# Reordering the GELU, LRU-output and attention-softmax steps among the weight-panel splits on the Scalar and Vector engines

A Trainium2 kernel in raw Bass, reviewed for correctness before it was run.

## The reference

~~~python
import math
import jax, jax.numpy as jnp
from jax import lax
import numpy as np
D_MODEL = 1024
BATCH = 1
SEQ = 256
DEPTH = 2
CHUNK = 64
N_HEADS = 16
N_KV_HEADS = 4
HEAD_DIM = 64
GROUP = N_HEADS // N_KV_HEADS
ATTN_WIDTH = N_HEADS * HEAD_DIM
KV_WIDTH = N_KV_HEADS * HEAD_DIM
WINDOW = 128
WINDOW_CHUNKS = WINDOW // CHUNK
ROPE_THETA = 10000.0
LRU_WIDTH = D_MODEL
LRU_BLOCKS = 16
LRU_BLOCK_DIM = LRU_WIDTH // LRU_BLOCKS
CONV_WIDTH = 4
LRU_C = 8.0
D_FF = ((8 * D_MODEL // 3 + 255) // 256) * 256
IN_WIDTH = 2 * LRU_WIDTH + ATTN_WIDTH + 2 * KV_WIDTH + 2 * D_MODEL
EPS = 1e-6
NEG_INF = -1e30
kernel_name = "hawk_swa_sink_parallel_hybrid"
def rmsnorm(x, g):
    xf = x.astype(jnp.float32)
    y = xf * lax.rsqrt(jnp.mean(xf * xf, axis=-1, keepdims=True) + EPS)
    return (y * g.astype(jnp.float32)).astype(x.dtype)
def rope_tables(positions):
    inv_freq = ROPE_THETA ** (-jnp.arange(0, HEAD_DIM, 2, dtype=jnp.float32) / HEAD_DIM)
    ang = positions.astype(jnp.float32)[..., None] * inv_freq
    return jnp.cos(ang)[:, :, None, :], jnp.sin(ang)[:, :, None, :]
def apply_rope(x, cos, sin):
    xf = x.astype(jnp.float32)
    x1, x2 = xf[..., : HEAD_DIM // 2], xf[..., HEAD_DIM // 2:]
    out = jnp.concatenate([x1 * cos - x2 * sin, x2 * cos + x1 * sin], axis=-1)
    return out.astype(x.dtype)
def _lin_rec_combine(c1, c2):
    a1, b1 = c1
    a2, b2 = c2
    return a1 * a2, a2 * b1 + b2
def rglru_branch(u, gate, conv_w, conv_b, w_a, b_a, w_x, b_x, lam):
    B, S, _ = u.shape
    upad = jnp.pad(u, ((0, 0), (CONV_WIDTH - 1, 0), (0, 0)))
    uc = conv_b
    for k in range(CONV_WIDTH):
        uc = uc + upad[:, k:k + S] * conv_w[k]
    ub = uc.reshape(B, S, LRU_BLOCKS, LRU_BLOCK_DIM)
    r = jax.nn.sigmoid(jnp.einsum("bsnd,nde->bsne", ub, w_a) + b_a).reshape(B, S, LRU_WIDTH)
    i = jax.nn.sigmoid(jnp.einsum("bsnd,nde->bsne", ub, w_x) + b_x).reshape(B, S, LRU_WIDTH)
    log_a = -LRU_C * r.astype(jnp.float32) * jax.nn.softplus(-lam.astype(jnp.float32))
    a = jnp.exp(log_a)
    mult = jnp.sqrt(-jnp.expm1(2.0 * log_a))
    b = mult * i.astype(jnp.float32) * uc.astype(jnp.float32)
    _, h = lax.associative_scan(_lin_rec_combine, (a, b), axis=1)
    return (h * jax.nn.gelu(gate.astype(jnp.float32))).astype(u.dtype)
def _band(t, n_chunks):
    B, S, H, D = t.shape
    pad = (WINDOW_CHUNKS - 1) * CHUNK
    tp = jnp.pad(t, ((0, 0), (pad, 0), (0, 0), (0, 0)))
    tp = tp.reshape(B, n_chunks + WINDOW_CHUNKS - 1, CHUNK, H, D)
    return jnp.concatenate([tp[:, j:j + n_chunks] for j in range(WINDOW_CHUNKS)], axis=2)
def swa_sink_attention(q, k, v, cos, sin, sinks):
    B, S, _ = q.shape
    nC = S // CHUNK
    q = apply_rope(q.reshape(B, S, N_HEADS, HEAD_DIM), cos, sin)
    k = apply_rope(k.reshape(B, S, N_KV_HEADS, HEAD_DIM), cos, sin)
    v = v.reshape(B, S, N_KV_HEADS, HEAD_DIM)
    qc = q.reshape(B, nC, CHUNK, N_KV_HEADS, GROUP, HEAD_DIM)
    k_band = _band(k, nC)
    v_band = _band(v, nC)
    K = WINDOW_CHUNKS * CHUNK
    key_chunk = (jnp.arange(nC)[:, None] - (WINDOW_CHUNKS - 1)
                 + (jnp.arange(K) // CHUNK)[None, :])
    valid = (key_chunk >= 0)[:, None, :]
    s = jnp.einsum("bcqhgd,bckhd->bhgcqk", qc, k_band).astype(jnp.float32)
    s = jnp.where(valid, s * (1.0 / math.sqrt(HEAD_DIM)), NEG_INF)
    sink = jnp.broadcast_to(sinks.astype(jnp.float32).reshape(N_KV_HEADS, GROUP, 1, 1, 1),
                            s.shape[:-1] + (1,))
    p = jax.nn.softmax(jnp.concatenate([s, sink], axis=-1), axis=-1)[..., :-1]
    o = jnp.einsum("bhgcqk,bckhd->bcqhgd", p.astype(v.dtype), v_band)
    return o.reshape(B, S, ATTN_WIDTH)
def setup_inputs(seed: int = 0) -> dict:
    key = jax.random.key(seed)
    ks = jax.random.split(key, 24)
    f32 = jnp.float32
    def nrm(k, shape, fan_in):
        return jax.random.normal(k, shape, f32) * (fan_in ** -0.5)
    def gain(k):
        return 1.0 + 0.02 * jax.random.normal(k, (DEPTH, D_MODEL), f32)
    x = jax.random.normal(ks[0], (BATCH, SEQ, D_MODEL), f32)
    start = jax.random.randint(ks[1], (BATCH,), 0, 1024, dtype=jnp.int32) * CHUNK
    positions = start[:, None] + jnp.arange(SEQ, dtype=jnp.int32)[None, :]
    a0 = jax.random.uniform(ks[2], (DEPTH, LRU_WIDTH), f32, 0.9, 0.999)
    u0 = a0 ** (1.0 / LRU_C)
    lru_lambda = jnp.log(u0) - jnp.log1p(-u0)
    return {
        "x": x,
        "positions": positions,
        "pre_mix_g": gain(ks[3]),
        "w_in": nrm(ks[4], (DEPTH, D_MODEL, IN_WIDTH), D_MODEL),
        "conv_w": nrm(ks[5], (DEPTH, CONV_WIDTH, LRU_WIDTH), CONV_WIDTH),
        "conv_b": 0.01 * jax.random.normal(ks[6], (DEPTH, LRU_WIDTH), f32),
        "lru_wa": nrm(ks[7], (DEPTH, LRU_BLOCKS, LRU_BLOCK_DIM, LRU_BLOCK_DIM), LRU_BLOCK_DIM),
        "lru_ba": 0.01 * jax.random.normal(ks[8], (DEPTH, LRU_BLOCKS, LRU_BLOCK_DIM), f32),
        "lru_wx": nrm(ks[9], (DEPTH, LRU_BLOCKS, LRU_BLOCK_DIM, LRU_BLOCK_DIM), LRU_BLOCK_DIM),
        "lru_bx": 0.01 * jax.random.normal(ks[10], (DEPTH, LRU_BLOCKS, LRU_BLOCK_DIM), f32),
        "lru_lambda": lru_lambda,
        "attn_sinks": 0.5 * jax.random.normal(ks[11], (DEPTH, N_HEADS), f32),
        "w_pa": nrm(ks[12], (DEPTH, LRU_WIDTH, D_MODEL), LRU_WIDTH),
        "w_pb": nrm(ks[13], (DEPTH, ATTN_WIDTH, D_MODEL), ATTN_WIDTH),
        "w_o": nrm(ks[14], (DEPTH, D_MODEL, D_MODEL), D_MODEL),
        "post_mix_g": gain(ks[15]),
        "pre_ffn_g": gain(ks[16]),
        "w_ffn_gate": nrm(ks[17], (DEPTH, D_MODEL, D_FF), D_MODEL),
        "w_ffn_up": nrm(ks[18], (DEPTH, D_MODEL, D_FF), D_MODEL),
        "w_ffn_down": nrm(ks[19], (DEPTH, D_FF, D_MODEL), D_FF),
        "post_ffn_g": gain(ks[20]),
    }
def reference(x, positions, pre_mix_g, w_in, conv_w, conv_b, lru_wa, lru_ba, lru_wx, lru_bx,
              lru_lambda, attn_sinks, w_pa, w_pb, w_o, post_mix_g, pre_ffn_g,
              w_ffn_gate, w_ffn_up, w_ffn_down, post_ffn_g):
    cos, sin = rope_tables(positions)
    s1 = LRU_WIDTH
    s2 = s1 + LRU_WIDTH
    s3 = s2 + ATTN_WIDTH
    s4 = s3 + KV_WIDTH
    s5 = s4 + KV_WIDTH
    s6 = s5 + D_MODEL
    for l in range(DEPTH):
        xn = rmsnorm(x, pre_mix_g[l])
        proj = xn @ w_in[l]
        u_lru = proj[..., :s1]
        g_lru = proj[..., s1:s2]
        q = proj[..., s2:s3]
        k = proj[..., s3:s4]
        v = proj[..., s4:s5]
        gate_a = jax.nn.sigmoid(proj[..., s5:s6])
        gate_b = jax.nn.sigmoid(proj[..., s6:])
        y_a = rglru_branch(u_lru, g_lru, conv_w[l], conv_b[l], lru_wa[l], lru_ba[l],
                           lru_wx[l], lru_bx[l], lru_lambda[l]) @ w_pa[l]
        y_b = swa_sink_attention(q, k, v, cos, sin, attn_sinks[l]) @ w_pb[l]
        mixed = (gate_a * y_a + gate_b * y_b) @ w_o[l]
        x = x + rmsnorm(mixed, post_mix_g[l])
        h = rmsnorm(x, pre_ffn_g[l])
        f = (jax.nn.silu(h @ w_ffn_gate[l]) * (h @ w_ffn_up[l])) @ w_ffn_down[l]
        x = x + rmsnorm(f, post_ffn_g[l])
    return x
_drawn_inputs = setup_inputs
def setup_inputs(seed=0):
    import zlib
    import numpy as np
    out = dict(_drawn_inputs(seed))
    spreads = {}
    factors = {'lru_ba': 23.346, 'lru_bx': 8.0, 'attn_sinks': 8.0, 'post_ffn_g': 3.559}
    for name, (base, spread) in spreads.items():
        noise = np.random.default_rng([zlib.crc32(name.encode()), seed]).standard_normal(out[name].shape)
        drawn = base * np.exp(spread * noise) if base else spread * noise
        out[name] = __import__('jax').numpy.asarray(drawn.astype(out[name].dtype))
    for name, factor in factors.items():
        out[name] = (out[name] * factor).astype(out[name].dtype)
    return out
~~~

## The kernel before

This version passed the check below.

Parts that the change does not touch are left out, as marked.

~~~python
from contextlib import ExitStack
import numpy as np
import concourse.bass as bass
from concourse import mybir
P = 128
F32 = mybir.dt.float32
F32R = mybir.dt.float32r
I32 = mybir.dt.int32
ALU = mybir.AluOpType
ACT = mybir.ActivationFunctionType
AX = mybir.AxisListType
HEAD_DIM = 64
CHUNK = 64
ROPE_THETA = 10000.0
LRU_C = 8.0
EPS = 1e-6
GELU_CUBE = 0.044715
GELU_SCALE = 0.7978845608028654
RAW = 3
RING = 4
PANEL = 2048
class Signal:
# ... lines 23 to 27 left out
def panel_plan(groups):
    plan = [("kv", 0), ("kv", 1), ("q0", 0), ("q0", 1)]
    plan += [("u", j) for j in range(4)] + [("q1", 0), ("q1", 1)]
    for name in ("gate_a", "gelu", "gate_b", "pa", "pb", "wo"):
        plan += [(name, j) for j in range(4)]
    for c in range(groups):
# ... lines 34 to 40 left out
def work_bank_uses(groups):
# ... lines 42 to 44 left out
    uses += [("gates", 2), ("gates", 3)] + [("gates", c) for c in range(4, 8)] + four("gate_a")
    uses += four("gelu") + four("gate_b")
    uses += [("pv", 0), ("pv", 1), ("pa", 0), ("pa", 1), ("pv", 2)]
    uses += [("pa", 2), ("pa", 3), ("pv", 3), ("pb", 0), ("pb", 1), ("pb", 2), ("turn_m", 0)]
# ... lines 49 to 54 left out
def trunk(nc, x, positions, pre_mix_g, w_in, conv_w, conv_b, lru_wa, lru_ba, lru_wx, lru_bx,
          lru_lambda, attn_sinks, w_pa, w_pb, w_o, post_mix_g, pre_ffn_g, w_ffn_gate, w_ffn_up,
          w_ffn_down, post_ffn_g, out):
    _, S, D = x.shape
    DEPTH = w_in.shape[0]
    NT = S // P
    KD = D // P
    GROUPS = w_ffn_gate.shape[2] // 512
    TAIL_COL = 512 * GROUPS
    NH = attn_sinks.shape[1]
    NC = S // CHUNK
    CW = conv_w.shape[1]
    assert (S, D, NT, KD, NH, NC, CW) == (256, 1024, 2, 8, 16, 4, 4)
    assert w_ffn_gate.shape[2] == TAIL_COL + 256
    PLAN = panel_plan(GROUPS)
    NPAN = len(PLAN)
    AT = {name: n for n, name in enumerate(PLAN)}
    COL_U, COL_G, COL_Q, COL_KV, COL_GA, COL_GB = 0, 1024, 2048, 3072, 3584, 4608
    with ExitStack() as ctx:
        def sb(name, shape, dt=F32):
            return ctx.enter_context(nc.sbuf_tensor(name, shape, dt))
        def sem(name):
            return ctx.enter_context(nc.semaphore(name))
# ... lines 78 to 82 left out
        XA = [sb(f"act_a_{s}", [P, KD, S], F32R) for s in ("hi", "lo")]
        XB = [sb(f"act_b_{s}", [P, KD, S], F32R) for s in ("hi", "lo")]
# ... lines 85 to 87 left out
        U = sb("lru_u", [P, KD, S + CW - 1])
        UC = sb("lru_uc", [P, KD, S])
        IG = sb("lru_i", [P, KD, S])
        AG = sb("lru_a", [P, KD, S])
        QTOK = sb("q_tok", [P, NT, D])
        KTOK = sb("k_tok", [P, NT, 4, P])
        VT = sb("v_tok", [P, NT, 256])
        VS = sb("v_shifted", [P, 256])
        QT = sb("q_feat", [P, KD, S])
        KT = sb("k_feat", [P, 4, S])
        GT = sb("temps", [P, 2, 512])
# ... lines 99 to 148 left out
        work = [ctx.enter_context(nc.psum_tensor(f"work_{b}", [P, 512], F32)) for b in range(4)]
        acc = ctx.enter_context(nc.psum_tensor("acc", [P, 4, 512], F32))
# ... lines 151 to 159 left out
        SPLIT_AT = {n: [m for m in range(RING, NPAN) if max(m - RING, BEFORE[m]) == n] for n in range(NPAN)}
# ... lines 161 to 190 left out
        g_sq = signal("gelu_square", 4)
        g_in = signal("gelu_inner", 4)
        g_th = signal("gelu_tanh", 4)
        g_read = signal("gelu_psum_read", 4)
# ... lines 195 to 206 left out
        o_hi_done = signal("o_hi_done", 4)
        o_done = signal("o_done", 4)
        ya_read = signal("ya_read", 4)
        yb_read = signal("yb_read", 4)
        m_done = signal("mixed_done", 4)
        m_turned = signal("mixed_turned", 4)
        m_hi_done = signal("mixed_hi_done", 4)
        m_lo_done = signal("mixed_lo_done", 4)
        tile0 = signal("first_tile_multiplied", 7)
        branch_read = signal("branch_psum_read", 4)
        x_done = signal("x_updated", 4)
        f_th = signal("silu_tanh", 2 * GROUPS + 2)
        f_gate = signal("silu_done", 2 * GROUPS + 2)
        f_up = signal("ffn_product_done", 2 * GROUPS + 2)
        f_turned = signal("ffn_turned", 2 * GROUPS + 1)
        f_hi_done = signal("ffn_hi_done", 2 * GROUPS + 1)
        f_done = signal("ffn_done", 2 * GROUPS + 1)
        x_loaded = [sem(f"x_loaded_{t}") for t in range(NT)]
        rows_loaded, pos_loaded, sinks_loaded, history_done = (
            sem(n) for n in ("rows_loaded", "pos_loaded", "sinks_loaded", "history_done"))
        cleared = signal("blockdiag_cleared", 2)
        ident_done, consts_done = (sem(n) for n in ("ident_done", "consts_done"))
        vec_turned, vec_copied, sines_ready, sines_done, exp_ready, exp_done = (
            sem(n) for n in ("vec_turned", "vec_copied", "sines_ready", "sines_done", "exp_ready", "exp_done"))
        dve_step, act_step, pool_step, stored = (
            sem(n) for n in ("dve_step", "act_step", "pool_step", "stored"))
        USES = work_bank_uses(GROUPS)
        USE = {name: n for n, name in enumerate(USES)}
        FREED_BY = {"xn": (xa_done, 0), "u": (u_done, 0), "gates": (gates_done, 0),
                    "gelu": (g_read, 0), "gate_a": (gate_th, 0), "gate_b": (gate_th, 4),
                    "pv": (o_done, 0), "pa": (ya_read, 0), "pb": (yb_read, 0), "turn_m": (m_lo_done, 0),
                    "h": (xa_done, 4), "fg": (f_gate, 0), "fu": (f_up, 0), "fgu": (f_up, 2 * GROUPS),
                    "turn_f": (f_done, 0)}
        def bank(name, n):
            if name == "turn":
                return acc[:, 2 + n % 2, :]
            return work[USE[name, n] % 4]
        def multiplied(name, c, t):
            first = {("kv", 0): 1, ("q0", 0): 2, ("pb", 1): 3, ("fg", 0): 5, ("fu", 0): 6}.get((name, c))
            if t == 0 and first:
                return tile0, first
            return panel_used, AT[name, 2 * c + 1] + 1
        NORM_ORDER = [2, 3, 4, 5, 6, 0, 7, 1]
        def for_layers(eng, layer):
            if DEPTH > 1:
                with eng.Fori(0, DEPTH - 1) as l:
                    layer(l, False)
            layer(DEPTH - 1, True)
        block = ctx.enter_context(nc.Block())
        @block.sync
        def _(sp):
            def load(l, n):
                name, j = PLAN[n]
                sig, slot = raw_loaded[n % RAW].sem, raw[:, n % RAW, :]
                if name == "fgu":
                    dst = slot.rearrange("p (k f) -> p k f", k=4)
                    for i, w in enumerate((w_ffn_gate, w_ffn_up)):
                        src = w[l][512 * j:512 * j + 512, TAIL_COL:TAIL_COL + 256]
                        sp.dma_start(dst[:, :, 256 * i:256 * i + 256],
                                     src.rearrange("(k p) f -> p k f", p=P)).then_inc(sig, 16)
                    return
                if name in ("u", "gelu"):
                    c = {"u": COL_U, "gelu": COL_G}[name] + 256 * j
                    src = w_in[l][:, c:c + 256]
                elif name in ("wo", "down"):
                    src = (w_o if name == "wo" else w_ffn_down)[l][256 * j:256 * j + 256, :]
                else:
                    w, c = {"kv": (w_in, COL_KV), "q0": (w_in, COL_Q), "q1": (w_in, COL_Q + 512),
                            "gate_a": (w_in, COL_GA), "gate_b": (w_in, COL_GB), "pa": (w_pa, 0),
                            "pb": (w_pb, 0), "fg": (w_ffn_gate, 0), "fu": (w_ffn_up, 0)}[name]
                    c += 512 * (j // 2)
                    src = w[l][512 * (j % 2):512 * (j % 2) + 512, c:c + 512]
                sp.dma_start(slot.rearrange("p (k f) -> p k f", k=src.shape[0] // P),
                             src.rearrange("(k p) f -> p k f", p=P)).then_inc(sig, 16)
            sp.dma_start(xres[:, 0, :], x[0, 0:P, :]).then_inc(x_loaded[0], 16)
            sp.dma_start(g_pre[:, :], pre_mix_g[0].partition_broadcast(P)).then_inc(pre_loaded.sem, 16)
            load(0, 0)
            sp.dma_start(xres[:, 1, :], x[0, P:S, :]).then_inc(x_loaded[1], 16)
            for l in range(DEPTH):
                for i, src in enumerate((conv_w, conv_b, lru_ba, lru_bx, lru_lambda)):
                    row = (l * 8 + (0 if i == 0 else CW + i - 1)) * KD
                    if i == 0:
                        part = src[l].rearrange("c (k p) -> (c k) p", p=P)
                    elif i in (2, 3):
                        part = src[l].rearrange("(k b) e -> k (b e)", b=2)
                    else:
# ... lines 293 to 364 left out
        def _(pe):
# ... lines 366 to 387 left out
            def layer(l, last_layer):
# ... lines 389 to 408 left out
                def t_panel_product(name, j, dst, hi, lo, t):
                    n = AT[name, j]
                    wh, wl = t_panel(w_hi, SLOT[n], 4), t_panel(w_lo, SLOT[n], 4)
                    for k in range(4):
                        last = t_products(dst, hi, lo, 4 * (j % 2) + k, t, wh[:, k, :], wl[:, k, :],
                                          j % 2 == 0 and k == 0, j % 2 == 1 and k == 3)
                    return last
                def t_product(name, j, dsts, hi, lo):
# ... lines 417 to 426 left out
                def tile_pass(t, parts, hi, lo, before_last=None):
                    for i, (name, j0, dst) in enumerate(parts):
                        for j in (j0, j0 + 1):
                            if before_last and i == len(parts) - 1 and j == j0 + 1:
                                before_last()
                            if t == 0:
# ... lines 433 to 438 left out
                def row_panel(n, k0, hi, lo, t, first, final):
                    wh, wl = t_panel(w_hi, SLOT[n], 2), t_panel(w_lo, SLOT[n], 2)
                    for kk in range(2):
                        for half in range(2):
                            cols = slice(512 * half, 512 * half + 512)
                            last = t_products(acc[:, 2 * t + half, :], hi, lo, k0 + kk, t, wh[:, kk, cols],
                                              wl[:, kk, cols], first and kk == 0, final and kk == 1)
                    return last
                def scores(c):
# ... lines 448 to 506 left out
                def turn_f(c):
                    for t in range(NT):
                        nk = 4 if c < GROUPS else 2
                        if nk == 4 or t == 0:
                            dst = claim(l, "turn_f", 2 * c + t)
                        pe.wait_ge(*f_up.at(l, 2 * c + t + 1))
                        for k in range(nk):
                            col = (k + (t * nk if nk == 2 else 0)) * P
                            last = nc.tensor.transpose(dst[:, col:col + P],
                                                       f_prod_t[:, 2 * (c % 2) + t, k * P:k * P + P], ident[:, :])
                        if nk == 4 or t == 1:
                            last.then_inc(f_turned.sem, 1)
                def down_panel(j, t, first, final):
# ... lines 520 to 541 left out
                turn_qk(4, 6)
                f_product("gelu", 0, xn_hi, xn_lo)
                pe.wait_ge(*qk_done.at(l, 6))
                scores(0)
                f_product("gelu", 1, xn_hi, xn_lo)
                f_product("gelu", 2, xn_hi, xn_lo)
                scores(1)
                f_product("gelu", 3, xn_hi, xn_lo)
                turn_p(0)
                t_pair("gate_b", 0, xn_hi, xn_lo, between=lambda: scores(2))
                turn_p(1)
                t_pair("gate_b", 1, xn_hi, xn_lo, between=lambda: scores(3))
                turn_p(2)
                pv_product(0)
# ... lines 556 to 569 left out
                for t in range(NT):
                    for j in range(4):
                        n = AT["wo", j]
                        if t == 0:
                            split_ready(n)
                            pe.wait_ge(*m_lo_done.at(l, 1 + 2 * (j // 2)))
                            if j == 2:
                                turn_m(1, 1)
                        elif j == 3:
                            turn_x(l, 4, "h", 0)
                        if t == 1 and j == 0:
                            pe.wait_ge(*m_lo_done.at(l, 4))
                        last = row_panel(n, 2 * j, z_hi, z_lo, t, j == 0, j == 3)
                        if t == NT - 1:
                            last.then_inc(panel_used.sem, 1)
                        elif j == 3:
                            last.then_inc(tile0.sem, 1)
                for t in range(NT):
# ... lines 588 to 604 left out
                for t in range(NT):
                    for j in range(end - 3, end + 1):
                        if t == 0 and j == end - 1:
                            turn_f(GROUPS)
                        if t == 1 and j == end and not last_layer:
                            turn_x(l + 1, 0, "xn", 0)
                        last = down_panel(j, t, False, j == end)
                        if t == NT - 1:
                            last.then_inc(panel_used.sem, 1)
                        elif j == end:
                            last.then_inc(tile0.sem, 1)
            for_layers(pe, layer)
        @block.scalar
        def _(act):
# ... lines 619 to 661 left out
            def layer(l, last_layer):
# ... lines 663 to 707 left out
                def gelu_square(j):
                    if j >= 2:
                        act.wait_ge(*z_lo_done.at(l, j - 1))
                    done(activate(GT[:, j % 2, :], used("gelu", j), ACT.Square,
                                  scale=GELU_CUBE ** 0.5), g_sq, j + 1)
                def gelu_tanh(j):
                    act.wait_ge(*g_in.at(l, j + 1))
                    done(activate(GT[:, j % 2, :], GT[:, j % 2, :], ACT.Tanh, scale=GELU_SCALE), g_th, j + 1)
                def multipliers():
                    for half in range(2):
                        act.wait_ge(*v_done.at(l, half + 1))
                        v = UC[:, 4 * half:4 * half + 4, :]
                        done(activate(v, v, ACT.Sqrt), mult_done, half + 1)
                def z_hi_part(j):
                    act.wait_ge(*z_done.at(l, j + 1))
                    done(activate(two(z_hi, j), pair(GT[:, j % 2, :]), ACT.Copy), z_hi_done, j + 1)
                def gate(name, c):
                    if name == "gate_a":
                        act.wait_ge(*qk_turned.at(l, 2 * c + 2))
                    for t in range(NT):
# ... lines 728 to 733 left out
                        else:
                            done(activate(thB(c, t), pair(ps), ACT.Tanh, scale=0.5), gate_th, 2 * c + t + 5)
                def exps(c):
                    _, nk = key_span(c)
                    if c == 1:
# ... lines 739 to 747 left out
                    done(activate(sm[:, c, 3, :], sm[:, c, 0, :], ACT.Exp), sink_exp, c + 1)
                def p_copy(c):
                    act.wait_ge(*(h_done.at(l, 2) if c < 2 else pv.at(l, c - 1)))
                    for par in range(2):
                        act.wait_ge(*p_turned.at(l, 2 * c + par + 1))
                        done(activate(prob_t(c)[:, 4 * par:4 * par + 4, :], four(acc[:, 2 + par, :]), ACT.Copy),
                             pt_done, 2 * c + par + 1)
                def o_hi_part(c):
                    act.wait_ge(*pv.at(l, c + 1))
                    done(activate(xn_hi[:, :, CHUNK * c:CHUNK * c + CHUNK],
                                  bank("pv", c)[:, :].rearrange("p (k s) -> p k s", k=KD), ACT.Copy),
                         o_hi_done, c + 1)
                def m_hi_part(c, t):
                    act.wait_ge(*m_turned.at(l, 2 * c + t + 1))
                    done(activate(z_hi[:, 4 * c:4 * c + 4, P * t:P * t + P], four(bank("turn_m", 2 * c + t)[:, :]),
                                  ACT.Copy, scale=0.5), m_hi_done, 2 * c + t + 1)
                def silu_tanh(c, t):
                    name, width = ("fg", 512) if c < GROUPS else ("fgu", 256)
                    sig, n = multiplied(name, c % GROUPS if c < GROUPS else 0, t)
                    act.wait_ge(*sig.at(l, n))
                    if c:
                        act.wait_ge(*f_gate.at(l, 2 * c + t - 1))
                    ps = bank(name, 2 * c + t if c < GROUPS else t)[:, 0:width]
                    done(activate(f_th_t[:, t, 0:width], ps, ACT.Tanh, scale=0.5), f_th, 2 * c + t + 1)
                def f_hi_part(c):
                    if c < GROUPS:
                        for t in range(NT):
                            act.wait_ge(*f_turned.at(l, 2 * c + t + 1))
                            k = 4 * (c % 2)
                            done(activate(z_hi[:, k:k + 4, P * t:P * t + P], four(bank("turn_f", 2 * c + t)[:, :]),
                                          ACT.Copy, scale=0.5), f_hi_done, 2 * c + t + 1)
                    else:
                        act.wait_ge(*f_turned.at(l, 2 * c + 1))
                        k = 4 * (c % 2)
                        ps = bank("turn_f", 2 * c)[:, :].rearrange("p (t k s) -> p k t s", t=2, k=2)
                        done(activate(z_hi[:, k:k + 2, :].rearrange("p k (t s) -> p k t s", t=2), ps, ACT.Copy,
                                      scale=0.5), f_hi_done, 2 * c + 1)
                for n, (name, j) in enumerate(PLAN[:AT["down", 2 * GROUPS - 3]]):
                    if name == "u":
                        done(activate(two(U[:, :, CW - 1:], j), pair(used("u", j)), ACT.Copy), u_done, j + 1)
                    if name == "gelu":
                        gelu_square(j)
                        if j:
                            z_hi_part(j - 1)
                    if (name, j) == ("gate_b", 0):
                        z_hi_part(3)
                    if (name, j) in (("gate_b", 1), ("gate_b", 3)):
                        gate("gate_b", j // 2)
                    if (name, j) == ("gate_b", 3):
                        o_hi_part(0)
                        o_hi_part(1)
                    if (name, j) == ("wo", 0):
                        act.wait_ge(*tile0.at(l, 4))
                        norm(1, 2, acc[:, 0:2, :].rearrange("p b f -> p (b f)"))
                    if (name, j) == ("wo", 1):
                        act.wait_ge(*x_done.at(l, 1))
                        norm(2, 3, xres[:, 0, :])
                    if (name, j) == ("wo", 2):
                        xa_hi(l, 4, "h", 0)
                    if (name, j) == ("wo", 3):
                        act.wait_ge(*panel_used.at(l, n + 1))
                        norm(3, 4, acc[:, 2:4, :].rearrange("p b f -> p (b f)"))
                        panels_hi(n - 1)
                        panels_hi(n)
                    if name == "fg" and j < 2:
                        silu_tanh(0, j)
                    elif name == "fg" and j % 2:
                        silu_tanh(j // 2, 0)
                        silu_tanh(j // 2, 1)
                    if name == "fu" and j % 2 == 0 and j:
                        f_hi_part(j // 2 - 1)
                    if name != "wo" or j < 2:
                        panels_hi(n)
                    if name == "gelu":
                        gelu_tanh(j)
                    if name == "u" and j > 1:
                        gates(2 * j - 4, 2 * j - 2)
                    if (name, j) == ("q1", 0):
                        gates(4, 6)
                    if (name, j) == ("q1", 1):
                        gates(6, 8)
                        decay(0)
                    if (name, j) == ("gate_a", 0):
                        decay(1)
                    if (name, j) == ("gate_a", 1):
                        gate("gate_a", 0)
                        qk_copy(0, 2)
                    if (name, j) == ("gate_a", 2):
                        qk_copy(2, 4)
                        multipliers()
                    if (name, j) == ("gate_a", 3):
                        gate("gate_a", 1)
                        qk_copy(4, 6)
                    if (name, j) == ("gelu", 0):
                        exps(0)
                    if (name, j) == ("gelu", 2):
                        exps(1)
                    if (name, j) == ("gelu", 3):
                        p_copy(0)
                    if (name, j) == ("gate_b", 0):
                        exps(2)
                    if (name, j) == ("gate_b", 1):
                        p_copy(1)
                    if (name, j) == ("gate_b", 2):
                        exps(3)
                    if (name, j) == ("gate_b", 3):
                        p_copy(2)
                    if (name, j) == ("pa", 0):
                        p_copy(3)
                    if (name, j) == ("pa", 1):
                        o_hi_part(2)
                    if (name, j) == ("pa", 2):
                        o_hi_part(3)
                    if (name, j) == ("pb", 1):
                        m_hi_part(0, 0)
                        m_hi_part(0, 1)
                    if (name, j) == ("pb", 3):
                        m_hi_part(1, 0)
                        m_hi_part(1, 1)
                    if (name, j) == ("wo", 3):
                        act.wait_ge(*x_done.at(l, 2))
                        norm(4, 5, xres[:, 1, :])
                        xa_hi(l, 4, "h", 1)
                f_hi_part(GROUPS - 1)
                silu_tanh(GROUPS, 0)
                silu_tanh(GROUPS, 1)
                f_hi_part(GROUPS)
                act.wait_ge(*tile0.at(l, 7))
                norm(5, 6, acc[:, 0:2, :].rearrange("p b f -> p (b f)"))
                def next_hi(n):
                    act.wait_ge(*panel_used.at(l, LAST_OF[n] + 1))
                    split_hi(l + 1, n)
                if not last_layer:
                    next_hi(0)
                    act.wait_ge(*x_done.at(l, 3))
                    norm(6, 0, xres[:, 0, :])
                    next_hi(1)
                    xa_hi(l + 1, 0, "xn", 0)
                act.wait_ge(*panel_used.at(l, NPAN))
                norm(6 if last_layer else 7, 7, acc[:, 2:4, :].rearrange("p b f -> p (b f)"))
                if not last_layer:
                    next_hi(2)
                    act.wait_ge(*x_done.at(l, 4))
                    norm(8, 1, xres[:, 1, :])
                    next_hi(3)
                    xa_hi(l + 1, 0, "xn", 1)
                    own(activate(idle[:, :], eps_t[:, :], ACT.Copy))
# ... lines 895 to 897 left out
        def _(dve):
# ... lines 899 to 994 left out
            def layer(l, last_layer):
# ... lines 996 to 1007 left out
                def conv(j):
                    dve.wait_ge(*tap_done.at(l, 2 * j + 2))
                    for k in range(1, CW):
                        for c in (2 * j, 2 * j + 1):
                            if k > 1:
                                dve.wait_ge(dve_step, step[0] - (k < CW - 1 or c % 2 == 0))
                            ins = v.scalar_tensor_tensor(UC[:, c, :], U[:, c, k:k + S], vec[:, k, c:c + 1],
                                                         UC[:, c, :], ALU.mult, ALU.add)
# ... lines 1016 to 1060 left out
                def lru_scan(half):
# ... lines 1062 to 1066 left out
                    done(ins, h_done, half + 1)
                def gelu_inner(j):
                    dve.wait_ge(*g_sq.at(l, j + 1))
                    g = GT[:, j % 2, :]
                    done(v.scalar_tensor_tensor(g, g, 1.0, bank("gelu", j)[:, :], ALU.add, ALU.mult), g_in, j + 1)
                def gelu_outer(j):
                    dve.wait_ge(*g_th.at(l, j + 1))
                    g = GT[:, j % 2, :]
                    done(v.scalar_tensor_tensor(g, g, 1.0, bank("gelu", j)[:, :], ALU.add, ALU.mult), g_read, j + 1)
                def z_part(j):
                    g = pair(GT[:, j % 2, :])
                    done(v.scalar_tensor_tensor(g, g, 0.5, two(h_lru, j), ALU.mult, ALU.mult), z_done, j + 1)
                def z_lo_part(j):
                    dve.wait_ge(*z_hi_done.at(l, j + 1))
                    done(v.tensor_tensor(two(z_lo, j), pair(GT[:, j % 2, :]), bits(two(z_hi, j)), ALU.subtract),
                         z_lo_done, j + 1)
                def score_max(c):
                    _, nk = key_span(c)
                    if c == 0:
# ... lines 1086 to 1091 left out
                    done(v.tensor_tensor(sm[:, c, 0, :], sink[:, 0, :], sm[:, c, 1, :], ALU.add), bias_done, c + 1)
                def softmax(c):
                    _, nk = key_span(c)
                    dve.wait_ge(*sink_exp.at(l, c + 1))
# ... lines 1096 to 1142 left out
                        dve.wait_ge(*f_up.at(l, 2 * c + t - 1))
                    dve.wait_ge(*f_th.at(l, 2 * c + t + 1))
                    ps = bank("fg", 2 * c + t)[:, :] if c < GROUPS else bank("fgu", t)[:, 0:256]
                    w = 512 if c < GROUPS else 256
                    done(v.scalar_tensor_tensor(f_silu_t[:, t, 0:w], f_th_t[:, t, 0:w], 1.0, ps, ALU.add, ALU.mult),
                         f_gate, 2 * c + t + 1)
                def f_product(c, t):
                    if c < GROUPS:
                        sig, n = multiplied("fu", c, t)
                        dve.wait_ge(*sig.at(l, n))
                        ps, w = bank("fu", 2 * c + t)[:, :], 512
                    else:
                        ps, w = bank("fgu", t)[:, 256:512], 256
                    dve.wait_ge(*f_gate.at(l, 2 * c + t + 1))
                    done(v.tensor_tensor(f_prod_t[:, 2 * (c % 2) + t, 0:w], f_silu_t[:, t, 0:w], ps, ALU.mult),
                         f_up, 2 * c + t + 1)
                def f_lo_part(c):
                    k = 4 * (c % 2)
                    if c < GROUPS:
                        for t in range(NT):
                            dve.wait_ge(*f_hi_done.at(l, 2 * c + t + 1))
                            cols = slice(P * t, P * t + P)
                            done(v.scalar_tensor_tensor(z_lo[:, k:k + 4, cols], four(bank("turn_f", 2 * c + t)[:, :]),
                                                        0.5, bits(z_hi[:, k:k + 4, cols]), ALU.mult, ALU.subtract),
                                 f_done, 2 * c + t + 1)
                        return
                    dve.wait_ge(*f_hi_done.at(l, 2 * c + 1))
                    ps = bank("turn_f", 2 * c)[:, :].rearrange("p (t k s) -> p t k s", t=2, k=2)
                    for t in range(NT):
                        cols = slice(P * t, P * t + P)
                        ins = v.scalar_tensor_tensor(z_lo[:, k:k + 2, cols], ps[:, t, :, :], 0.5,
                                                     bits(z_hi[:, k:k + 2, cols]), ALU.mult, ALU.subtract)
                        if t == 0:
                            own(ins)
                    done(ins, f_done, 2 * c + 1)
                own(v.tensor_copy(vec[:, :, :], vecs[:, bass.ds(l, 1), :, :].rearrange("p o v k -> p (o v) k")))
                own(v.tensor_copy(sink[:, :, :], sinks[:, bass.ds(l, 1), :, :].rearrange("p o n h -> p (o n) h")))
                for n, (name, j) in enumerate(PLAN[:AT["down", 2 * GROUPS - 3]]):
                    if (name, j) == ("kv", 0):
                        rope("kv", 0)
                    if (name, j) == ("kv", 1):
                        rope("kv", 1)
                    if (name, j) == ("gelu", 0):
                        gelu_inner(0)
                    elif name == "gelu":
                        z_part(j - 1)
                        gelu_inner(j)
                    if (name, j) == ("gate_b", 0):
                        z_part(3)
                    if name == "pa" and j % 2:
                        branch_a(j // 2)
                    if (name, j) == ("pb", 1):
                        branch_b(0, 0)
                        branch_b(0, 1)
                    if (name, j) == ("pb", 2):
                        branch_b(1, 0)
                    if (name, j) == ("pb", 3):
                        branch_b(1, 1)
                    if (name, j) == ("wo", 0):
                        add_branch(1, 2, 1, 0, 1)
                    if (name, j) == ("wo", 1):
                        norm(2, 3, 3, 0, 2)
                        xa_lo(l, 4, "h", 0)
                    if (name, j) == ("wo", 3):
                        add_branch(3, 4, 2, 1, 1)
                        panels_lo(n - 1)
                    if name == "fg" and j < 2:
                        silu(0, j)
                        if j == 0:
                            f_product(0, 0)
                    elif name == "fg" and j % 2:
                        silu(j // 2, 0)
                        silu(j // 2, 1)
                    if (name, j) == ("fu", 1):
                        f_product(0, 1)
                    elif name == "fu" and j % 2:
                        f_product(j // 2, 0)
                        f_product(j // 2, 1)
                    if name == "fu" and j % 2 == 0 and j:
                        f_lo_part(j // 2 - 1)
                    if name != "wo" or j < 2:
                        panels_lo(n)
                    if (name, j) == ("kv", 0):
                        rope("q0", 0)
                    if name == "u":
                        conv(j)
                    if (name, j) == ("q0", 1):
                        rope("q0", 1)
                    if (name, j) == ("q1", 1):
                        rope("q1", 0)
                        rope("q1", 1)
                    if (name, j) == ("gate_a", 0):
                        lru_v(0)
                    if (name, j) == ("gate_a", 1):
                        lru_v(1)
                    if (name, j) == ("gate_a", 2):
                        lru_scan(0)
                    if (name, j) == ("gate_a", 3):
                        lru_scan(1)
                    if name == "gelu":
                        if j:
                            z_lo_part(j - 1)
                        gelu_outer(j)
                    if (name, j) == ("gate_b", 0):
                        z_lo_part(3)
                    for at, c in ((("gelu", 1), 0), (("gelu", 3), 1), (("gate_b", 1), 2), (("gate_b", 3), 3)):
                        if (name, j) == at:
                            softmax(c)
                    for at, c in ((("gelu", 0), 0), (("gelu", 2), 1), (("gate_b", 0), 2), (("gate_b", 2), 3)):
                        if (name, j) == at:
                            score_max(c)
                    if (name, j) == ("gate_b", 3):
                        o_lo_part(0)
                        o_lo_part(1)
                    if (name, j) == ("pa", 1):
                        o_lo_part(2)
                    if (name, j) == ("pa", 2):
                        o_lo_part(3)
                    if (name, j) == ("pb", 1):
                        m_lo_part(0, 0)
                        m_lo_part(0, 1)
                    if (name, j) == ("pb", 3):
                        m_lo_part(1, 0)
                        m_lo_part(1, 1)
                    if (name, j) == ("wo", 3):
                        norm(4, 5, 4, 1, 2)
                        panels_lo(n)
                        xa_lo(l, 4, "h", 1)
                f_lo_part(GROUPS - 1)
                for t in range(NT):
                    silu(GROUPS, t)
                    f_product(GROUPS, t)
                f_lo_part(GROUPS)
                add_branch(5, 6, 3, 0, 2)
                if not last_layer:
                    split_lo(l + 1, 0)
                    normed(l + 1, 0, rstd_done.at(l, 6), 1, 0, 1)
                    xa_lo(l + 1, 0, "xn", 0)
                    split_lo(l + 1, 1)
                add_branch(6 if last_layer else 7, 7, 4, 1, 2)
                if not last_layer:
                    split_lo(l + 1, 2)
                    normed(l + 1, 1, rstd_done.at(l, 8), 2, 1, 1)
                    split_lo(l + 1, 3)
                    xa_lo(l + 1, 0, "xn", 1)
                    own(v.tensor_copy(sm[:, 0, 5, 0:1], eps_t[:, :]))
                    dve.sem_clear(dve_step)
            for_layers(dve, layer)
INS = ["x", "positions", "pre_mix_g", "w_in", "conv_w", "conv_b", "lru_wa", "lru_ba", "lru_wx", "lru_bx",
       "lru_lambda", "attn_sinks", "w_pa", "w_pb", "w_o", "post_mix_g", "pre_ffn_g", "w_ffn_gate",
       "w_ffn_up", "w_ffn_down", "post_ffn_g"]
def kernel(**inputs):
    import concourse.bacc as bacc
# ... lines 1296 to 1298 left out
    for name in INS:
        a = np.ascontiguousarray(inputs[name])
        arrays[f"in_{name}"] = a
        args.append(nc.dram_tensor(f"in_{name}", a.shape, mybir.dt.from_np(a.dtype), kind="ExternalInput").ap())
    shape = inputs["x"].shape
    args.append(nc.dram_tensor("out_0", shape, F32, kind="ExternalOutput").ap())
# ... lines 1305 to 1308 left out
~~~

## The change

The edit changes the order in which the Scalar and Vector queues work through the `gelu` and `gate_b` panels. The Vector engine now issues `gelu_inner(j)` first, then `z_part(j-1)`, and handles `score_max` and `softmax` before `panels_lo(n)`. The Scalar engine splits the next panel before `z_hi_part`. The aim is to start the tanh, the exponentials and the probability transposes sooner, with the arithmetic and semaphores unchanged; two tables, `SCORES_AT` and `SOFTMAX_AT`, replace the scattered conditions.

~~~diff
--- before.py
+++ after.py
@@ -245,8 +245,10 @@
             first = {("kv", 0): 1, ("q0", 0): 2, ("pb", 1): 3, ("fg", 0): 5, ("fu", 0): 6}.get((name, c))
             if t == 0 and first:
                 return tile0, first
             return panel_used, AT[name, 2 * c + 1] + 1
+        SCORES_AT = [("gelu", 0), ("gelu", 2), ("gate_b", 0), ("gate_b", 2)]
+        SOFTMAX_AT = [("gelu", 1), ("gelu", 3), ("gate_b", 1), ("gate_b", 3)]
         NORM_ORDER = [2, 3, 4, 5, 6, 0, 7, 1]
         def for_layers(eng, layer):
             if DEPTH > 1:
                 with eng.Fori(0, DEPTH - 1) as l:
@@ -786,12 +788,8 @@
                     if name == "u":
                         done(activate(two(U[:, :, CW - 1:], j), pair(used("u", j)), ACT.Copy), u_done, j + 1)
                     if name == "gelu":
                         gelu_square(j)
-                        if j:
-                            z_hi_part(j - 1)
-                    if (name, j) == ("gate_b", 0):
-                        z_hi_part(3)
                     if (name, j) in (("gate_b", 1), ("gate_b", 3)):
                         gate("gate_b", j // 2)
                     if (name, j) == ("gate_b", 3):
                         o_hi_part(0)
@@ -817,8 +815,10 @@
                     if name == "fu" and j % 2 == 0 and j:
                         f_hi_part(j // 2 - 1)
                     if name != "wo" or j < 2:
                         panels_hi(n)
+                    if name == "gelu" and j or (name, j) == ("gate_b", 0):
+                        z_hi_part((j - 1) % 4)
                     if name == "gelu":
                         gelu_tanh(j)
                     if name == "u" and j > 1:
                         gates(2 * j - 4, 2 * j - 2)
@@ -837,20 +837,14 @@
                         multipliers()
                     if (name, j) == ("gate_a", 3):
                         gate("gate_a", 1)
                         qk_copy(4, 6)
-                    if (name, j) == ("gelu", 0):
-                        exps(0)
-                    if (name, j) == ("gelu", 2):
-                        exps(1)
+                    if (name, j) in SCORES_AT:
+                        exps(SCORES_AT.index((name, j)))
                     if (name, j) == ("gelu", 3):
                         p_copy(0)
-                    if (name, j) == ("gate_b", 0):
-                        exps(2)
                     if (name, j) == ("gate_b", 1):
                         p_copy(1)
-                    if (name, j) == ("gate_b", 2):
-                        exps(3)
                     if (name, j) == ("gate_b", 3):
                         p_copy(2)
                     if (name, j) == ("pa", 0):
                         p_copy(3)
@@ -1181,15 +1175,16 @@
                     if (name, j) == ("kv", 0):
                         rope("kv", 0)
                     if (name, j) == ("kv", 1):
                         rope("kv", 1)
-                    if (name, j) == ("gelu", 0):
-                        gelu_inner(0)
-                    elif name == "gelu":
-                        z_part(j - 1)
+                    if name == "gelu":
                         gelu_inner(j)
-                    if (name, j) == ("gate_b", 0):
-                        z_part(3)
+                    if name == "gelu" and j or (name, j) == ("gate_b", 0):
+                        z_part((j - 1) % 4)
+                    if (name, j) in SCORES_AT:
+                        score_max(SCORES_AT.index((name, j)))
+                    if (name, j) in SOFTMAX_AT:
+                        softmax(SOFTMAX_AT.index((name, j)))
                     if name == "pa" and j % 2:
                         branch_a(j // 2)
                     if (name, j) == ("pb", 1):
                         branch_b(0, 0)
@@ -1244,14 +1239,8 @@
                             z_lo_part(j - 1)
                         gelu_outer(j)
                     if (name, j) == ("gate_b", 0):
                         z_lo_part(3)
-                    for at, c in ((("gelu", 1), 0), (("gelu", 3), 1), (("gate_b", 1), 2), (("gate_b", 3), 3)):
-                        if (name, j) == at:
-                            softmax(c)
-                    for at, c in ((("gelu", 0), 0), (("gelu", 2), 1), (("gate_b", 0), 2), (("gate_b", 2), 3)):
-                        if (name, j) == at:
-                            score_max(c)
                     if (name, j) == ("gate_b", 3):
                         o_lo_part(0)
                         o_lo_part(1)
                     if (name, j) == ("pa", 1):
~~~

## The check

The check is the build for the chip, then a run in the instruction-level simulator with its race detector on. The run must end, and the outputs must be finite and agree with the reference within bounds. The ways it can end:

A. it passes
B. a data race: two accesses to the same memory (SBUF, PSUM or DRAM) that nothing orders, a PSUM bank conflict among them
C. a semaphore race: a wait that different increments can meet, or an increment or clear that is not ordered with a wait and can change what the wait sees
D. deadlock or hang: instructions wait on each other for ever, whether the build finds the cycle, the simulator stops, or the run times out
E. NaN or inf turns up in an output or on the way
F. wrong values: finite, but they differ from the reference by more than the check allows
G. a read of memory that was never written or still holds another tile's data, or an access out of bounds
H. the build refuses the kernel: no space, an operand or instruction that the hardware rules do not allow, or a check of the builder such as low-precision accumulation
I. the chip stops the program with an error

## The review, before the run

**Index mapping.** `(j - 1) % 4` gives 0, 1, 2 for `gelu` 1 to 3 and 3 for `("gate_b", 0)`. The `and`/`or` precedence skips `gelu` 0. `SCORES_AT.index` and `SOFTMAX_AT.index` reproduce the old chunk numbers. Every signal still gets the same number of increments per layer, in the same order per signal. Safe.

**The GELU ring.**
- Scalar order for `gelu` j is square(j), `panels_hi`, `z_hi_part(j-1)`, tanh(j).
- Vector order is inner(j), `z_part(j-1)`, score or softmax, `panels_lo`, `z_lo_part(j-1)`, outer(j).
- `z_hi_part(j-1)` waits for `z_done`, whose producer needs only `g_sq` of the earlier square(j).
- `z_lo_part(j-1)` waits for `z_hi_done`, which comes before tanh(j) on the Scalar queue. Nothing waits backwards.

**Reuse of `GT`.** There are two slots. `gelu_square(2)` waits for `z_lo_done` 1 and `gelu_square(3)` for 2. Those are the last readers of slots 0 and 1. Inner(j) and `z_part(j-1)` touch opposite slots.

**`score_max` before `panels_lo`.**
- `score_max(0)` needs `scores(0)`, which PE issues after `gelu` 0 and `qk_done` 6. `qk_copy(4, 6)` has already been issued at `gate_a` 3.
- `score_max(1)` follows PE's `gelu` 2, whose panel was split four panels earlier. Scores appear to live in `acc[0:2]`, which only the earlier `exps(0)` must release.
- `score_max(2)` needs `turn_p(0)` and the first `gate_b` panel. That panel was split at `gelu` 0. Its banks need `g_read` 1 and 2, both issued by the end of Vector's `gelu` 1.
- `score_max(3)` needs `turn_p(1)`, hence `softmax(1)` at `gelu` 3, and `g_read` up to 4, also at `gelu` 3.
- None of these needs the `panels_lo` that now follows.

**`softmax` before `panels_lo`.** `softmax(0..3)` wait for `exps(0..3)`, issued at `gelu` 0, `gelu` 2, `gate_b` 0 and `gate_b` 2 on the Scalar queue. Each is one iteration earlier than its softmax, so no cycle forms. `softmax(3)` now precedes `panels_lo` at `gate_b` 3, which shortens the chain to `turn_p(3)`.

**Lost transitive ordering.** `bias_done` no longer implies that outer(j) and `z_lo_part(j-1)` have finished. PE's reuse of the `gelu` banks goes through `FREED_BY["gelu"] = (g_read, 0)`. Scalar's reuse of `GT` waits on `z_lo_done`. `h_lru` is last read by `z_part(3)`, which `z_hi_part(3)` still orders through `z_done`. No visible consumer relied on the old implication.

**Least trusted place.** `z_part(j)` reads what `gelu_outer(j)` wrote on the same engine, and `z_part` has no wait of its own. The VectorE page of the Trainium skill says back-to-back Vector read-after-write needs a semaphore. Formerly a `score_max` or `softmax` sat between them; now only inner(j+1) does, and before `z_part(3)` nothing does. `g_sq` does not cover outer(j).

Safety therefore rests on `done(ins, sig, n)` waiting for its own increment, and its body is not shown.
- For a wait: `done` takes a target count `n`, which a bare increment would not need. PE uses plain `then_inc`. `own`, its private counterpart, must wait, because `dve.sem_clear(dve_step)` directly follows one. `f_lo_part` also wraps its first half in `own`, which suggests that every operation is meant to be waited for.
- Against: `f_product` and `silu` wait explicitly on Vector's own `f_gate` and `f_up`, which would then be redundant.
- The first reading is the likelier one, and under it outer(j) has landed before inner(j+1) is issued.

**Other points.** PSUM readers of one bank remain chained by `g_sq`, `g_in`, `g_th` and `bias_done`. `step[0]` is counted at build time, so reordering keeps it consistent. No shapes, dtypes, allocations or numerics change.

Chances: A 74%, B 14%, C 2%, D 6%, E 1%, F 1%, G 1%, H 1%, I 0%.
Forecast: A

## The result

The version failed with a data race.

~~~text
RaceCondition: Single-core race (core 0)
READ(temps) without proper synchronization with prior op WRITE(temps) which is DVE instruction #153, but this READ is only synchronized with DVE instructions through #151.
Prior Instruction I-6361 : DVE TensorScalarPtr wait:S[gelu_tanh]>=1 out=[dt.float32@temps_set:[[1024, 128], [1, 512]]] in=[dt.float32@temps_set:[[1024, 128], [1, 512]], 1, dt.float32@work_0_set:[[512, 128], [1, 512]]] op0=AluOpType.add reverse0=False op1=AluOpType.mult reverse1=False apply_transpose=False is_tensor_scalar_addr=False is_scalar_tensor_tensor=True is_tensor_tensor_scan=False negate_second_output=False  update:S[gelu_psum_read]++1
Current Instruction I-6364 : DVE TensorScalarPtr out=[dt.float32@temps_set:[[1024, 128], [1, 512]]] in=[dt.float32@temps_set:[[1024, 128], [1, 512]], 0.5, dt.float32@lru_u_set+3:[[2072, 128], [259, 2], [1, 256]]] op0=AluOpType.mult reverse0=False op1=AluOpType.mult reverse1=False apply_transpose=False is_tensor_scalar_addr=False is_scalar_tensor_tensor=True is_tensor_tensor_scan=False negate_second_output=False  update:S[z_done]++1
~~~

## The repair

A later version passed the same check. Against the failing version:

~~~diff
--- before.py
+++ after.py
@@ -1062,18 +1062,19 @@
                 def gelu_inner(j):
                     dve.wait_ge(*g_sq.at(l, j + 1))
                     g = GT[:, j % 2, :]
                     done(v.scalar_tensor_tensor(g, g, 1.0, bank("gelu", j)[:, :], ALU.add, ALU.mult), g_in, j + 1)
                 def gelu_outer(j):
                     dve.wait_ge(*g_th.at(l, j + 1))
                     g = GT[:, j % 2, :]
                     done(v.scalar_tensor_tensor(g, g, 1.0, bank("gelu", j)[:, :], ALU.add, ALU.mult), g_read, j + 1)
                 def z_part(j):
+                    dve.wait_ge(*g_read.at(l, j + 1))
                     g = pair(GT[:, j % 2, :])
                     done(v.scalar_tensor_tensor(g, g, 0.5, two(h_lru, j), ALU.mult, ALU.mult), z_done, j + 1)
                 def z_lo_part(j):
                     dve.wait_ge(*z_hi_done.at(l, j + 1))
                     done(v.tensor_tensor(two(z_lo, j), pair(GT[:, j % 2, :]), bits(two(z_hi, j)), ALU.subtract),
                          z_lo_done, j + 1)
                 def score_max(c):
                     _, nk = key_span(c)
                     if c == 0:
~~~

## Why

**The fault.** `gelu_outer(j)` and `z_part(j)` both run on the Vector engine and share slot `GT[:, j % 2, :]`. The first writes the slot in place and signals `g_read`. The second reads the slot and issues no wait. In the failing version nothing else on the queue orders that read after that write.

**Which trip.** The printed instructions are `gelu_outer(0)` and `z_part(0)`.
- The prior one waits `S[gelu_tanh]>=1`, which is `j + 1` for j = 0, and updates `gelu_psum_read`.
- The current one has no wait, multiplies by 0.5, and reads `lru_u_set+3` with two rows of step 259, the first pair of channel blocks. It updates `z_done`.

**Order before the change.** On the Vector queue, `gelu` 0 ran `gelu_inner(0)`, `panels_lo`, `gelu_outer(0)`, `score_max(0)`. Then `gelu` 1 began with `z_part(0)`. So `score_max(0)` stood between writer and reader. A `softmax` or `score_max` stood there in each of the four trips: `score_max(0)`, `softmax(0)`, `score_max(1)`, `softmax(1)`. That version passed, so something inside those routines ordered the write. Most of their lines are left out. The likely cover is their waits between their own dependent steps, since the tool counts synchronization as "DVE instructions through" a number.

**Order after the change.** `gelu` 0 runs `gelu_inner(0)`, `score_max(0)`, `panels_lo`, `gelu_outer(0)`. Then `gelu` 1 runs `gelu_inner(1)`, `z_part(0)`. Only `gelu_inner(1)` stands between. It waits for `g_sq` 2, the second `gelu_square` on Scalar. For j = 1 the only wait shown for that square is the one inside `used("gelu", j)` for its PSUM product, because `z_lo_done` is awaited under `if j >= 2`. By the report below it does not depend on `gelu_outer(0)`. The last ordering the reader has therefore predates the write: the tool says the write is #153 and the read is synchronized only through #151. The numbers also show that `done` does not wait for its own increment; otherwise #153 would have been covered.

**The other trips (not run separately).**
- `z_part(1)` follows `gelu_inner(2)`, whose square waits for `z_lo_done` 1. Vector issues `z_lo_part(0)` before `gelu_outer(1)`, so that wait does not cover it.
- `z_part(2)` is alike: `gelu_square(3)` waits for `z_lo_part(1)`, which comes before `gelu_outer(2)`.
- `z_part(3)` at `gate_b` 0 comes straight after `gelu_outer(3)` at the end of `gelu` 3.

**The repair.** Its one added line, `dve.wait_ge(*g_read.at(l, j + 1))` at the top of `z_part`, waits for the increment that `gelu_outer(j)` itself makes. This is a cure: the wait sits on the completion of the exact write, and covers all four trips, as each `z_part(j)` comes after its `gelu_outer(j)` on the queue. It adds no cycle, because `gelu_outer(j)` precedes `z_part(j)` on the same queue. The repair has no other changed line.

The Scalar reordering of `z_hi_part` and the two index tables play no part in this report. What matters is moving `score_max` and `softmax` ahead of `gelu_outer`. Placing `gelu_inner` before `z_part` did not supply an edge.

**Not settled.** Which instructions are #151 and #152, and which wait inside `score_max` or `softmax` gave the old cover.

## On a chip

Possibly, but nothing shown proves harm here: the VectorE page of the Trainium skill measures stale same-engine reads without a semaphore and says one intervening Vector instruction removes them, and `z_part(0)` to `z_part(2)` have `gelu_inner` in between. `z_part(3)` follows `gelu_outer(3)` directly, so it is the exposed trip, yet it reads the whole slot from its start rather than only the tail as in the measured copy, so whether it would read stale values is open.

## The review in hindsight

The review named the cause and chose another letter. Its least trusted place is exactly the failing pair: "`z_part(j)` reads what `gelu_outer(j)` wrote on the same engine, and `z_part` has no wait of its own", with the remark that `score_max` or `softmax` used to sit between.

The step that went wrong is "The first reading is the likelier one, and under it outer(j) has landed before inner(j+1) is issued." It assumed that `done` waits, from the form of its arguments and from what `own` seemed to do. The body of `done` is left out, so this could not be checked directly.

The visible code pointed the other way. In the Vector queue `silu(0, j)` is followed by `f_product(0, 0)`, which waits explicitly with `dve.wait_ge(*f_gate.at(l, 2 * c + t + 1))` on a signal Vector itself raises through `done`. `conv` also places its own `dve.wait_ge(dve_step, ...)` between dependent steps, but on another semaphore, so it says less about `done`. The review listed the first as a point against and then outweighed it with argument shape.

The paragraph on lost transitive ordering ended "No visible consumer relied on the old implication." It considered PE, Scalar and `h_lru`, but not Vector's own `z_part`.

## What to carry to other kernels

When instructions are moved on one engine's queue, list at least every same-engine write-then-read pair that had something between them, and find the wait or explicit drain that orders each pair in the new order. An unrelated routine in between may have been the only cover, as `score_max` and `softmax` were here. Program order is not that wait on the Vector engine: the VectorE page of the Trainium skill measures stale reads without a semaphore. Putting the wait for the producer's own signal inside the consuming routine keeps the pair ordered when the calls are moved, as long as the producer stays ahead of the consumer on the queue; moved behind it, the wait would hang.
